# A change to a kernel

A Trainium2 kernel in raw Bass. Each change is traced through the code before it is run; then its result is given, and at the end why.

## The inputs

From the reference program:

~~~python
D_MODEL = 1024
BATCH = 1
SEQ = 1024
DEPTH = 1
CONV_WIDTH = 4
RMS_EPS = 1e-6
LRU_WIDTH = D_MODEL
LRU_HEADS = 16
LRU_HEAD_DIM = LRU_WIDTH // LRU_HEADS
LRU_C = 8.0
SSD_INNER = 2 * D_MODEL
SSD_HEAD_DIM = 64
SSD_HEADS = SSD_INNER // SSD_HEAD_DIM
SSD_GROUPS = 4
SSD_HEADS_PER_GROUP = SSD_HEADS // SSD_GROUPS
SSD_STATE = 128
SSD_CHUNK = 128
SSD_CONV_DIM = SSD_INNER + 2 * SSD_GROUPS * SSD_STATE
PEER_HEADS = 8
PEER_KEYS = 128
PEER_EXPERTS = PEER_KEYS * PEER_KEYS
PEER_TOPK = 16
PEER_QUERY_DIM = 256
PEER_HALF = PEER_QUERY_DIM // 2
PEER_TOKEN_BLOCK = 128
IN_DIM = LRU_WIDTH + SSD_INNER + SSD_CONV_DIM + SSD_HEADS + 2 * D_MODEL
kernel_name = 'hybrid_rglru_ssd_peer_block'
~~~

The reference program's inputs, by name, type and shape:

~~~text
x: float32 [1, 1024, 1024]
c: float32 [1, 1024]
w_ada: float32 [1, 1024, 6144]
b_ada: float32 [1, 6144]
norm_pre_mix: float32 [1, 1024]
norm_post_mix: float32 [1, 1024]
norm_pre_ffn: float32 [1, 1024]
norm_post_ffn: float32 [1, 1024]
w_in: float32 [1, 1024, 8224]
lru_conv_w: float32 [1, 4, 1024]
lru_conv_b: float32 [1, 1024]
lru_wa: float32 [1, 16, 64, 64]
lru_ba: float32 [1, 1024]
lru_wx: float32 [1, 16, 64, 64]
lru_bx: float32 [1, 1024]
lru_lambda: float32 [1, 1024]
ssd_conv_w: float32 [1, 4, 3072]
ssd_conv_b: float32 [1, 3072]
ssd_dt_bias: float32 [1, 32]
ssd_a_log: float32 [1, 32]
ssd_d: float32 [1, 32]
ssd_norm_w: float32 [1, 2048]
w_lru_out: float32 [1, 1024, 1024]
w_ssd_out: float32 [1, 2048, 1024]
w_o: float32 [1, 1024, 1024]
peer_wq: float32 [1, 1024, 2048]
peer_sub_keys: float32 [1, 8, 2, 128, 128]
peer_down: float32 [1, 16384, 1024]
peer_up: float32 [1, 16384, 1024]
~~~

## The kernel

This version passes the check below. Parts that the changes do not touch are left out, as marked.

~~~python
from contextlib import ExitStack
import concourse.bass as bass
from concourse import mybir
F32 = mybir.dt.float32
F32R = mybir.dt.float32r
BF16 = mybir.dt.bfloat16
U32 = mybir.dt.uint32
ALU = mybir.AluOpType
ACT = mybir.ActivationFunctionType
AX = mybir.AxisListType
P = 128
T = 1024
TB = T // P
TH = 512
D = 1024
KD = D // P
CW = 4
EPS = 1e-6
LRU_C = 8.0
SI = 2048
SH = 32
SG = 4
SHG = SH // SG
SP_ = SI // SH
XBC = SI + 2 * SG * P
COL_LRU, COL_Z, COL_XBC = 0, D, D + SI
# ... lines 27 to 43 left out
class Machine:
# ... lines 45 to 47 left out
    def sb(self, stack, name, shape, dt=F32):
        return stack.enter_context(self.nc.sbuf_tensor(name, shape, dt))
    def ps(self, stack, name, shape, dt=F32):
        return stack.enter_context(self.nc.psum_tensor(name, shape, dt))
    def kept_sem(self, name):
        return self.stack.enter_context(self.nc.semaphore(name))
    def sem(self, name):
        self.phase_sems.append(self.nc.alloc_semaphore(name))
        return self.phase_sems[-1]
# ... lines 57 to 61 left out
def vectors_and_norm(m, inp, keep):
    nc = m.nc
    with ExitStack() as st:
        rows = m.sb(st, "vec_rows", [P, 3, P])
        x_in = m.sb(st, "x_in", [P, TB, D])
        junk = m.sb(st, "square_out", [P, D])
        w_ada = m.sb(st, "w_ada_sb", [P, 4, KD, TH])
        diag = m.sb(st, "mod_diag", [P, 4, P])
        ssq = m.sb(st, "x_ssq", [P, TB])
        std = m.sb(st, "x_std", [P, TB])
        rstd = m.sb(st, "x_rstd", [P, TB])
        h_full = m.sb(st, "h_full", [P, 2, TH])
# ... lines 74 to 81 stand in the diff
        cols, mod, gate_rows = keep["cols"], keep["mod"], keep["gate_rows"]
        hT = keep["hT"]
        consts_ready = keep["consts_ready"]
# ... lines 85 to 119 left out
        with nc.Block() as block:
            @block.sync
            def _(sp):
# ... lines 123 to 136 left out
                for n in range(FIRST):
                    piece(n)
                    for t in (2 * n, 2 * n + 1):
                        sp.dma_start(x_in[:, t, :], inp["x"][0, t * P:(t + 1) * P, :]).then_inc(x_loaded[t // 2], 16)
                for g, (seg, norm) in enumerate(((2, "norm_post_mix"), (5, "norm_post_ffn"))):
                    sp.dma_start(gate_rows[:, g, :], inp["b_ada"][0, seg * D:(seg + 1) * D].partition_broadcast(P)
                                 ).then_inc(row_vecs_loaded, 16)
                    sp.dma_start(norm_rows[:, g, :], inp[norm][0].partition_broadcast(P)).then_inc(row_vecs_loaded, 16)
# ... lines 145 to 147 left out
            def _(pool):
                pool.memset(ident[:], 0.0).then_inc(consts_set, 1)
                pool.memset(tri[:], 1.0).then_inc(consts_set, 1)
                pool.memset(ones[:], 1.0).then_inc(consts_ready, 1)
                pool.memset(eps[:], EPS).then_inc(consts_ready, 1)
# ... lines 153 to 158 left out
            def _(act):
# ... lines 160 to 162 left out
                for t in range(TB):
                    act.wait_ge(x_loaded[t // 2], 32)
                    act.activation(junk[:], x_in[:, t, :], ACT.Square, accum_out=ssq[:, t:t + 1]).then_inc(ssq_ready, 1)
                    act.wait_ge(ssq_ready, t + 1)
                act.activation(std[:], ssq[:], ACT.Sqrt, bias=eps[:], scale=1.0 / D).then_inc(std_ready, 1)
                for n in range(TURNS):
                    k, half = divmod(n, 2)
                    act.wait_ge(full_ready, n + 1)
                    act.copy(hT[0][:, k, half * TH:(half + 1) * TH], h_full[:, n % 2, :]).then_inc(hi_ready, 1)
            @block.vector
            def _(dve):
# ... lines 174 to 177 left out
                dve.tensor_copy(c_wide[:], c_cols[:].unsqueeze(2).to_broadcast([P, KD, P])).then_inc(c_ready, 1)
# ... lines 179 to 181 left out
                for t in range(TB):
                    dve.tensor_scalar(x_in[:, t, :], x_in[:, t, :], rstd[:, t:t + 1], None, ALU.mult).then_inc(xn_ready, 1)
                def piece(n):
                    i, half = divmod(n, 2)
                    dve.wait_ge(piece_done, n + 1)
                    if i < 4:
                        blocks = slice(half * 4, half * 4 + 4)
                        dve.wait_ge(mod_step, 2 * n)
                        dve.tensor_tensor(diag[:], ps_r[n % 4][:].rearrange("p (a b) -> p a b", b=P),
                                          ident[:].unsqueeze(1).to_broadcast([P, 4, P]), ALU.mult).then_inc(piece_out, 1)
# ... lines 192 to 231 left out
                dve.tensor_tensor(gate_rows[:], gate_rows[:], norm_rows[:], ALU.mult).then_inc(rows_ready, 1)
            @block.tensor
            def _(pe):
                pe.wait_ge(consts_ready, 4)
                pe.wait_ge(vec_loaded, 16 * VECS)
                for t, (row, n) in enumerate(VEC_TILES):
                    if t >= 2:
                        pe.wait_ge(cols_ready, t - 1)
                    pe.transpose(ps_a[t % 2][:, 0:n], rows[0:n, t, :], ident[0:n, 0:n]).then_inc(cols_turned, 1)
# ... lines 241 to 265 left out
def pairs(eng, lo, hi, body):
    assert lo % 2 == 0 and hi % 2 == 0
    if lo == 0:
        body(0, 0)
        body(1, 1)
        lo = 2
    with eng.Fori(lo // 2, hi // 2) as p:
        body(p * 2, 0)
        body(p * 2 + 1, 1)
# ... lines 275 to 280 left out
    for sem in sems:
# ... lines 282 to 284 left out
def project_in(m, inp, keep, scratch):
    nc = m.nc
    N_LRU, N_XBC, N_Z, N_GATE = KD, XBC // P, SI // P, 2 * KD
    B_XBC = N_LRU
    B_Z = B_XBC + N_XBC
# ... lines 290 to 292 left out
    ident, hT, cols, sp_in, sp_out = keep["ident"], keep["hT"], keep["cols"], keep["sp_in"], keep["sp_out"]
    tri_, ones_ = keep["tri"][:], keep["ones"][:]
    with ExitStack() as st:
        w_raw = m.sb(st, "w_raw", [P, 2, KD, P])
        w_hi = m.sb(st, "w_hi", [P, 2, KD, P], F32R)
        w_lo = m.sb(st, "w_lo", [P, 2, KD, P], F32R)
        dt_raw = m.sb(st, "w_dt_raw", [P, KD, SH])
# ... lines 300 to 307 stand in the diff
        w_cur = m.sb(st, "lru_w_cur", [P, 2, P])
        r_, i_, a_ = (m.sb(st, n, [P, T]) for n in ("lru_r", "lru_i", "lru_a"))
        th, v_, sq, ix, hl = (m.sb(st, n, [P, T]) for n in ("lru_tanh", "lru_v", "lru_sqrt", "lru_ix", "lru_h"))
# ... lines 311 to 314 left out
        ps = [m.ps(st, f"p1_{i}", [P, 2, TH]) for i in range(2)]
        ps_g = m.ps(st, "p1_gates", [P, 2, TH])
        ps_dt = m.ps(st, "p1_dt", [P, 512])
        w_loaded = [m.sem(f"w_in_loaded{i}") for i in range(2)]
# ... lines 319 to 324 left out
        conv_step, silu_done = m.sem("conv_step"), m.sem("silu_done")
        stored = [m.sem(f"act_stored{i}") for i in range(2)]
# ... lines 327 to 331 left out
        acs_stored = m.sem("acs_stored")
        def w_in(col, j):
            return inp["w_in"][0, :, bass.ds(j * P + col, P)].rearrange("(k p) n -> p k n", p=P)
        SEGMENTS = ((0, B_XBC, COL_LRU), (B_XBC, B_Z, COL_XBC - B_XBC * P),
                    (B_Z, B_GATE, COL_Z - B_Z * P), (B_GATE, TILES, COL_GATE - B_GATE * P))
        def quads(eng, tile, lru):
            for seg in (2, 3):
                lo, hi, _ = SEGMENTS[seg]
# ... lines 340 to 344 left out
        with nc.Block() as block:
            @block.sync
            def _(sp):
                sp.dma_start(dt_raw[:], inp["w_in"][0, :, COL_DT:COL_DT + SH].rearrange("(k p) n -> p k n", p=P)
                             ).then_inc(small_loaded, 16)
                sp.dma_start(dt_bias[:], inp["ssd_dt_bias"][0].partition_broadcast(P)).then_inc(small_loaded, 16)
                sp.dma_start(a_row[:], inp["ssd_a_log"][0].partition_broadcast(P)).then_inc(a_loaded, 16)
                sp.dma_start(d_row[:], inp["ssd_d"][0].partition_broadcast(P)).then_inc(a_loaded, 16)
                def load(col):
                    def body(i, u):
                        wait_from(sp, lo_done, i - 1)
                        sp.dma_start(w_raw[:, u], w_in(col, i)).then_inc(w_loaded[u], 16)
                    return body
                pairs(sp, 0, B_XBC, load(SEGMENTS[0][2]))
                sp.wait_ge(zeroed, 1)
                for g, name in enumerate(("lru_wa", "lru_wx")):
                    for odd in range(2):
                        at = slice(64 * odd, 64 * odd + 64)
# ... lines 363 to 370 stand in the diff
                pool.memset(w_gate[:], 0.0).then_inc(zeroed, 1)
                pool.memset(pre[:, :, 0:CW - 1], 0.0).then_inc(zeroed, 1)
# ... lines 373 to 376 left out
                def cut(i, u, seg=0):
                    pool.wait_ge(w_loaded[u], of_buffer(i, u) + 16)
                    wait_from(pool, mm_done, i - 1)
                    alone(pool, pool_passed)
                    pool.tensor_copy(w_hi[:, u], w_raw[:, u]).then_inc(hi_done, 1)
                    pool.wait_ge(hi_done, i + 1)
                    pool.tensor_tensor(w_lo[:, u], w_raw[:, u], w_hi[:, u].bitcast(F32), ALU.subtract
# ... lines 384 to 451 left out
            def _(act):
# ... lines 453 to 462 left out
                def conv(i, u, seg):
                    act.wait_ge(mm_done, i + 1)
                    wait_from(act, conv_step, i * 4 - 4)
                    act.copy(pre[:, u, CW - 1:], ps[u][:].rearrange("p h n -> p (h n)")).then_inc(evac_done, 1)
                    if seg == 1:
                        act.wait_ge(conv_step, i * 4 + 4)
                        act.wait_ge(stored[u], of_buffer(i, u) + (16 - 8 * B_XBC))
                        act.activation(fin[:, u], acc[:, u], ACT.Silu).then_inc(silu_done, 1)
                        act.wait_ge(silu_done, i - B_XBC + 1)
                        act.dma_start(scratch["xbc"][bass.ds((i - B_XBC) * P, P), :], fin[:, u]).then_inc(stored[u], 16)
                def direct(i, u, seg):
                    act.wait_ge(mm_done, i + 1)
                    act.wait_ge(stored[u], of_buffer(i, u) + (16 - 8 * B_XBC))
# ... lines 476 to 479 left out
                    act.dma_start(dest[bass.ds((i - SEGMENTS[seg][0]) * P, P), :], fin[:, u]).then_inc(stored[u], 16)
                def lru(j, q):
# ... lines 482 to 499 left out
                    if q == 3:
                        act.wait_ge(scan_done, j + 2)
                        act.dma_start(scratch["y_lru"][bass.ds(j * P, P), :], hl[:]).then_inc(h_stored, 16)
                def decays():
# ... lines 504 to 506 left out
                    act.dma_start(scratch["acs"].rearrange("(q p) t -> p q t", p=P),
                                  hl[:, 0:2 * P].rearrange("p (q t) -> p q t", t=P)).then_inc(acs_stored, 16)
# ... lines 509 to 518 left out
                act.wait_ge(acs_stored, 16)
                quads(act, direct, lru)
                act.wait_ge(h_stored, 16 * (KD + 1))
                act.wait_ge(acs_stored, 16)
                for u in range(2):
                    act.wait_ge(stored[u], 8 * (TILES - B_XBC) + 16)
            @block.vector
            def _(dve):
# ... lines 527 to 550 left out
                def conv(i, u, seg):
# ... lines 552 to 556 left out
                    else:
                        dst = acc[:, u, :]
                        wait_from(dve, silu_done, j - 1)
                    dve.wait_ge(evac_done, i + 1)
                    col = lambda c: cols[:, bass.ds(j + c, 1)]
# ... lines 562 to 581 left out
                pairs(dve, B_XBC + 2, B_Z, lambda i, u: conv(i, u, 1))
                with dve.Fori(0, KD) as j:
# ... lines 584 to 587 left out
                    dve.wait_ge(sqrt_done, j + 1)
                    dve.wait_ge(ix_done, j + 2)
                    dve.tensor_tensor(v_[:], sq[:], ix[:], ALU.mult).then_inc(u_done, 1)
# ... lines 591 to 596 stand in the diff
    W = SHG * SP_
    WT = W // P
    STEPS = CH * SG
    ident, tri, ones = keep["ident"], keep["tri"], keep["ones"]
    d_row, acs_tok = keep["d_row"], keep["acs_tok"]
    by_head = lambda ap: ap.rearrange("p (c h) -> p c h", h=SH)
# ... lines 603 to 608 stand in the diff
        state = m.sb(st, "state", [P, SG, W])
        state_dec = m.sb(st, "state_dec", [P, W])
        xt = m.sb(st, "x_tok", [P, 2, W])
# ... lines 612 to 616 left out
        ell = m.sb(st, "decay_ls", [P, 2, SHG, P])
        mm_ = m.sb(st, "cb_decay", [P, 2, SHG, P])
        yo = m.sb(st, "y_tok", [P, 2, W])
        sq = m.sb(st, "y_sq", [P, 2, W])
        y_ch = m.sb(st, "y_chunk", [P, 2, SI // P, P])
        ss_all = keep["y_squares"]
        ps_x = m.ps(st, "p2_x", [P, 512])
        ps_cb = m.ps(st, "p2_cb", [P, 512])
        ps_o = m.ps(st, "p2_o", [P, 512])
# ... lines 626 to 633 stand in the diff
        state_zero = m.sem("state_zeroed")
        turned = m.sem("ssd_turned")
        off_done, state_mm, y_done, ss_done = m.sem("y_off_done"), m.sem("state_mm"), m.sem("y_done"), m.sem("ss_done")
# ... lines 637 to 642 left out
        by_tile = lambda name: scratch[name].rearrange("(k p) t -> p k t", p=P)
        def heads(ap):
            return ap.rearrange("p (h q) -> p h q", q=SP_)
# ... lines 646 to 651 stand in the diff
            return slice(n % SG * WT, n % SG * WT + WT)
        def loads(c):
            return (c + 1) // 2
        with nc.Block() as block:
            @block.sync
            def _(sp):
# ... lines 658 to 669 stand in the diff
                        sp.wait_ge(yg_done, (c - 1) * SG)
                        sp.wait_ge(ell_done, (c - 1) * SG)
                    sp.dma_start(acs[:, u], scratch["acs"][c * SH:(c + 1) * SH, :].partition_broadcast(P)
                                 ).then_inc(acs_loaded[u], 16)
                    sp.dma_start(xbc[:, u], by_tile("xbc")[:, :, at]).then_inc(loaded[u], 16)
# ... lines 675 to 680 stand in the diff
                    sp.wait_ge(y_stored[u], 8 * CH)
            @block.gpsimd
            def _(pool):
                pool.memset(state[:], 0.0).then_inc(state_zero, 1)
                pool.wait_ge(state_zero, 1)
                for n in range(STEPS):
                    v, g = n % 2, n % SG
# ... lines 688 to 698 left out
                    pool.tensor_tensor(heads(x_d[:, v]), heads(xt[:, v]),
                                       d_row[:, g * SHG:(g + 1) * SHG].unsqueeze(2).to_broadcast([P, SHG, SP_]),
# ... lines 701 to 703 left out
                    pool.tensor_tensor(heads(state_dec[:]), heads(state[:, g]), per_head(dec_chunk, n), ALU.mult
                                       ).then_inc(dec_done, 1)
            @block.tensor
            def _(pe):
# ... lines 708 to 725 stand in the diff
                    g = n % SG
                    if n == 0:
                        pe.wait_ge(state_zero, 1)
                    if n >= SG:
# ... lines 730 to 736 stand in the diff
                    pe.wait_ge(bt_done, n + 1)
                    pe.wait_ge(xdd_done, n + 1)
# ... lines 739 to 744 left out
                    for j in range(WT):
                        pe.matmul(ps_y[:, j * P:(j + 1) * P], yo[:, v, j * P:(j + 1) * P], ident[:],
                                  start=(j == 0), stop=False, is_transpose=True, skip_group_check=True)
                    pe.wait_ge(m_done, n + 1)
                    for h in range(SHG):
# ... lines 750 to 753 left out
                def squares(n):
# ... lines 755 to 757 left out
                    for j in range(WT):
                        mm = pe.matmul(ps_q[:, 0:P], ones[:], sq[:, n % 2, j * P:(j + 1) * P],
                                       start=(j == 0), stop=(j == WT - 1))
# ... lines 761 to 768 left out
                    if n >= 2:
                        squares(n - 2)
# ... lines 771 to 777 stand in the diff
                    c, g = divmod(n, SG)
                    if c == 0:
                        act.wait_ge(first_acs[g], 16)
                    else:
                        act.wait_ge(acs_loaded[c % 2], 16 * loads(c))
                    if n >= 2:
# ... lines 784 to 790 stand in the diff
                    act.activation(ell[:, n % 2], ell[:, n % 2], ACT.Exp, scale=-1.0).then_inc(ell_done, 1)
                def square_of(n):
# ... lines 793 to 795 left out
                    act.activation(sq[:, n % 2].rearrange("p (k t) -> p k t", t=P), y_ch[:, of_chunk(n), tiles(n), :],
                                   ACT.Square).then_inc(sq_done, 1)
                def keep_sum(n):
                    c, g = divmod(n, SG)
# ... lines 800 to 802 left out
                for n in range(STEPS):
# ... lines 804 to 808 left out
                    act.copy(xt[:, v], ps_x[:]).then_inc(xt_done, 1)
# ... lines 810 to 819 left out
            def _(dve):
                def add_up(n):
# ... lines 822 to 825 left out
                    dve.tensor_tensor(heads(yo[:, v]), heads(ps_o[:]), per_head(dec_out, n), ALU.mult).then_inc(yo_done, 1)
# ... lines 827 to 837 left out
                def add_state(n):
                    dve.wait_ge(state_mm, n + 1)
                    dve.wait_ge(dec_done, n + 1)
                    dve.tensor_tensor(state[:, n % SG], state_dec[:], ps_s[:], ALU.add).then_inc(state_done, 1)
# ... lines 842 to 849 left out
                def gate(n):
                    c, u = n // SG, of_chunk(n)
                    if c == 0:
                        dve.wait_ge(first_z, 16)
# ... lines 854 to 859 left out
                    dve.tensor_tensor(y_ch[:, u, tiles(n), :], ps_y[:].rearrange("p (k t) -> p k t", t=P),
                                      zc[:, u, tiles(n), :], ALU.mult).then_inc(yg_done, 1)
# ... lines 862 to 872 left out
def merge_and_mix(m, inp, keep, scratch):
    nc = m.nc
    KINDS = 1 + SI // D
    STAGES = 2 * KINDS
    TILES = STAGES * KD
    GW = SI // SG
# ... lines 879 to 892 stand in the diff
            junk = m.sb(plain, "pm_square", [P, D])
            xn = m.sb(plain, "x1_normed", [P, D])
            m.sb(plain, "wo_hi_rest", [P, KD, P])
            x1 = m.sb(plain, "x1_sb", [P, 2, D])
        wo_lo = m.sb(st, "w_o_lo", [P, KD, D], F32R)
# ... lines 898 to 918 stand in the diff
        part_done, add_done = m.sem("merge_parts"), m.sem("merge_sums")
        w_o_loaded, w_o_hi, w_o_lo = m.sem("w_o_loaded"), m.sem("w_o_hi_done"), m.sem("w_o_lo_done")
# ... lines 921 to 925 left out
        stored = [m.sem(f"pm_stored{i}") for i in range(2)]
        h_stored = [m.sem(f"h2_stored{i}") for i in range(2)]
        ADDS = 2 * (KINDS - 1) * KD
        def split(b):
            q, n = divmod(b, KD)
# ... lines 931 to 943 left out
        with nc.Block() as block:
            @block.sync
            def _(sp):
                def load_w(b):
                    q, n, half, kind = split(b)
                    w = inp["w_lru_out"][0] if kind == 0 else inp["w_ssd_out"][0, (kind - 1) * D:kind * D, :]
                    if b >= 2:
                        sp.wait_ge(lo_done, b - 1)
                    sp.dma_start(w_raw[:, b % 2], w[:, n * P:(n + 1) * P].rearrange("(k p) n -> p k n", p=P)
                                 ).then_inc(w_loaded[b % 2], 16)
                def load_gate(b):
                    q, n, half, kind = split(b)
                    if b >= 4:
                        sp.wait_ge(part_done, b - 3)
                    row = n * P + min(kind, 1) * D
                    sp.dma_start(gates[:, b % 4], scratch["gates"][row:row + P, half * TH:(half + 1) * TH]
                                 ).then_inc(g_loaded[b % 4], 16)
                def load_y(s):
                    q, n, half, kind = split(s)
                    src = scratch["y_lru"] if kind == 0 else scratch["y_ssd"]
                    row = n * P + (0 if kind == 0 else (kind - 1) * D)
                    if s >= KD + 4:
                        sp.wait_ge(y_lo_done, s - 3)
                    sp.dma_start(y_raw[:, s % 4], src[row:row + P, half * TH:(half + 1) * TH]).then_inc(y_loaded[s % 4], 16)
                def load_w_o(k):
                    if k == 0:
                        sp.wait_ge(y_lo_done, KD)
                    sp.dma_start(wo_raw[:, k, :], inp["w_o"][0, k * P:(k + 1) * P, :]).then_inc(w_o_loaded, 16)
                def load_x(t):
# ... lines 973 to 985 stand in the diff
                        load_w(b + 2)
                    for s in prepared_in(b):
                        if s + 4 < TILES:
                            load_y(s + 4)
                    if b + 4 < TILES:
                        load_gate(b + 4)
# ... lines 992 to 995 left out
                for t in range(TB):
                    sp.wait_ge(x1_done, t + 1)
                    sp.dma_start(scratch["x1"][t * P:(t + 1) * P, :], x1[:, t % 2]).then_inc(stored[t % 2], 16)
# ... lines 999 to 1001 left out
                    sp.dma_start(scratch["h2"].rearrange("(k p) t -> p k t", p=P)[:, :, t * P:(t + 1) * P],
                                 h2[:, t % 2]).then_inc(h_stored[t % 2], 16)
                for u in range(2):
                    sp.wait_ge(stored[u], 8 * TB)
                    sp.wait_ge(h_stored[u], 8 * TB)
            @block.gpsimd
            def _(pool):
                pool.memset(eps[:], EPS).then_inc(eps_set, 1)
                def cut(b):
# ... lines 1011 to 1013 left out
                    pool.tensor_tensor(w_lo[:, b % 2], w_raw[:, b % 2], w_hi[:, b % 3].bitcast(F32), ALU.subtract
                                       ).then_inc(lo_done, 1)
                def cut_w_o(k):
                    pool.wait_ge(w_o_hi, k + 1)
                    pool.tensor_tensor(wo_lo[:, k, :], wo_raw[:, k, :], wo_hi[:, k, :].bitcast(F32), ALU.subtract
# ... lines 1019 to 1023 left out
                cut_w_o(KD - 1)
            @block.scalar
            def _(act):
# ... lines 1027 to 1033 stand in the diff
                            act.wait_ge(y_loaded[s % 4], 16 * ((s - KD) // 4 + 1))
                        else:
                            act.wait_ge(y_normed, (q - 1 - half) * KD + n + 1)
# ... lines 1037 to 1040 left out
                def cut(b):
                    act.wait_ge(w_loaded[b % 2], 16 * (b // 2 + 1))
                    if b >= 3:
                        act.wait_ge(mm_done, b - 2)
                    act.copy(w_hi[:, b % 3], w_raw[:, b % 2]).then_inc(hi_done, 1)
                def roots(half):
                    p = rstd[:, :, half * TH:(half + 1) * TH]
                    act.activation(p, p, ACT.Sqrt, bias=eps[:], scale=1.0 / GW).then_inc(root_done, 1)
                def cut_w_o(k):
# ... lines 1050 to 1052 left out
                    act.copy(wo_hi[:, k, :], wo_raw[:, k, :]).then_inc(w_o_hi, 1)
                def cut_merged(t):
                    act.wait_ge(add_done, ADDS // 2 if t < TB // 2 else ADDS)
                    if t == 0:
                        act.wait_ge(y_lo_done, TILES)
                    elif t < 5:
                        act.wait_ge(mm_done, TILES)
# ... lines 1060 to 1067 stand in the diff
                for s in range(2, KD):
                    high(s)
                act.wait_ge(eps_set, 1)
# ... lines 1071 to 1085 left out
                for t in range(TB):
                    for which in range(2):
# ... lines 1088 to 1094 left out
                        act.activation(junk[:], src, ACT.Square, accum_out=stat[:, t, which, 0:1]).then_inc(ssq_done, 1)
                        act.wait_ge(ssq_done, s + 1)
                        act.activation(stat[:, t, which, 1:2], stat[:, t, which, 0:1], ACT.Sqrt, bias=eps[:],
                                       scale=1.0 / D).then_inc(std_done, 1)
# ... lines 1099 to 1109 left out
            def _(dve):
# ... lines 1111 to 1116 left out
                def norm(s):
                    q, n, half, kind = split(s)
                    if kind:
# ... lines 1120 to 1122 left out
                        dve.wait_ge(rstd_done, half * SG + group + 1)
# ... lines 1124 to 1131 left out
                def gate(b):
                    q, n, half, kind = split(b)
                    into = acc[:, n, half * TH:(half + 1) * TH]
                    dve.wait_ge(g_loaded[b % 4], 16 * (b // 4 + 1))
                    dve.wait_ge(mm_done, b + 1)
                    if kind == 0:
                        dve.tensor_tensor(into, ps[b % 2][:], gates[:, b % 4], ALU.mult).then_inc(part_done, 1)
                    else:
                        if adds_before(b):
                            dve.wait_ge(add_done, adds_before(b))
                        dve.tensor_tensor(part, ps[b % 2][:], gates[:, b % 4], ALU.mult).then_inc(part_done, 1)
# ... lines 1143 to 1163 left out
                for t in range(TB):
                    for which in range(2):
                        dve.wait_ge(std_done, 2 * t + which + 1)
                        dve.reciprocal(stat[:, t, which, 2:3], stat[:, t, which, 1:2]).then_inc(rec_done, 1)
                        dve.wait_ge(rec_done, 2 * t + which + 1)
                        if which == 0:
                            if t >= 2:
                                dve.wait_ge(stored[t % 2], 16 * (t // 2))
# ... lines 1172 to 1176 left out
                            dve.tensor_tensor(x1[:, t % 2], x1[:, t % 2], x_in[:, t % 2], ALU.add).then_inc(x1_done, 1)
                            if t + 3 < TB:
                                cut_merged(t + 3)
                        else:
                            if t >= 1:
                                dve.wait_ge(turned, t)
                            dve.tensor_scalar(xn[:], x1[:, t % 2], stat[:, t, 1, 2:3], None, ALU.mult).then_inc(xn_done, 1)
            @block.tensor
            def _(pe):
# ... lines 1186 to 1208 left out
                def mix(t):
# ... lines 1210 to 1316 left out
def queries(m, inp, keep, scratch):
    nc = m.nc
    ident, h2, x_tok = keep["ident"], keep["h2T"], keep["x_tok"]
    row_f, row_g, row_ids, chosen, iota = (keep[n] for n in ("row_f", "row_g", "row_ids", "chosen", "iota_row"))
    with ExitStack() as st:
# ... lines 1322 to 1328 left out
        w_raw = m.sb(st, "wq_raw", [P, 2, KD, P])
# ... lines 1330 to 1344 left out
        w_loaded = [m.sem(f"wq_loaded{i}") for i in range(2)]
# ... lines 1346 to 1353 left out
        with nc.Block() as block:
            @block.sync
            def _(sp):
                def load(n, u):
                    wait_from(sp, lo_done, n - 1)
                    sp.dma_start(w_raw[:, u], inp["peer_wq"][0, :, bass.ds(n * P, P)].rearrange("(k p) n -> p k n", p=P)
                                 ).then_inc(w_loaded[u], 16)
                    if isinstance(n, int) and n == 0:
                        for k in range(KD):
                            sp.dma_start(h_raw[:, k], scratch["h2"][k * P:(k + 1) * P, :]).then_inc(h_loaded[k], 16)
                        sp.dma_start(keys[:], inp["peer_sub_keys"][0].rearrange("h p k d -> k (h p) d")
                                     ).then_inc(keys_loaded, 16)
# ... lines 1366 to 1521 left out
WT = 64
PIECES = 8
def experts_down(m, inp, keep, scratch):
    nc = m.nc
    ident, h2, iota, chosen = keep["ident"], keep["h2T"], keep["iota_row"], keep["chosen"]
    x_tok, row_f, row_g, row_u, row_ids = (keep[n] for n in ("x_tok", "row_f", "row_g", "row_u", "row_ids"))
    STEPS = E1 // 2
    GRANULES = TD // QB
    IN_TILE = WT // QB
# ... lines 1531 to 1533 left out
    with ExitStack() as st:
# ... lines 1535 to 1584 left out
        def pieces_of(n):
            tiles = GRANULES // IN_TILE
# ... lines 1587 to 1591 left out
        with nc.Block() as block:
            @block.sync
            def _(sp):
                def load(n):
                    if n >= 2:
                        sp.wait_ge(turned, n - 1)
                    sp.dma_start(raw[:, n % 2], down[n]).then_inc(loaded[n % 2], 16)
# ... lines 1599 to 1801 left out
QUADS = P // 4
def experts_up(m, inp, keep, scratch, out):
    nc = m.nc
    ident, iota = keep["ident"], keep["iota_row"]
# ... lines 1806 to 1813 left out
    with ExitStack() as st:
# ... lines 1815 to 1827 left out
        acc = keep["y_acc"]
        x1 = up_raw
        stat = m.sb(st, "y_stat", [P, TB, 3])
        eps = m.sb(st, "eps6", [P, 1])
# ... lines 1832 to 1834 left out
        w_loaded = [m.sem(f"weights_loaded{i}") for i in range(2)]
# ... lines 1836 to 1847 left out
        with nc.Block() as block:
            @block.sync
            def _(sp):
# ... lines 1851 to 1860 left out
                for i, t in enumerate(FINISH):
# ... lines 1862 to 1864 left out
                    if i >= 1:
                        b = FINISH[i - 1]
                        sp.wait_ge(summed, i)
                        sp.dma_start(out[0, b * P:(b + 1) * P, :], acc[:, b, :]).then_inc(out_stored, 16)
                b = FINISH[-1]
                sp.wait_ge(summed, TB)
                sp.dma_start(out[0, b * P:(b + 1) * P, :], acc[:, b, :]).then_inc(out_stored, 16)
                sp.wait_ge(out_stored, 16 * TB)
            @block.gpsimd
            def _(pool):
                pool.memset(eps[:], EPS).then_inc(eps_set, 1)
# ... lines 1876 to 1908 left out
            def _(act):
                act.activation(coef[:], row_u[:], ACT.Gelu).then_inc(row_gelu, 1)
                def keep_rows(a):
                    act.wait_ge(quad_done, QUADS * (a + 1))
                    act.copy(acc[:, a, :], ps_r[:].rearrange("p a b -> p (a b)")).then_inc(rows_kept, 1)
# ... lines 1914 to 1931 left out
                for i, t in enumerate(FINISH):
# ... lines 1933 to 1940 left out
                    act.activation(square, acc[:, t, :], ACT.Square, accum_out=stat[:, t, 0:1]).then_inc(ssq, 1)
                    act.wait_ge(ssq, i + 1)
                    act.activation(stat[:, t, 1:2], stat[:, t, 0:1], ACT.Sqrt, bias=eps[:], scale=1.0 / D).then_inc(std, 1)
            @block.vector
            def _(dve):
# ... lines 1946 to 1955 left out
                def spread_rows(n):
                    a, i = divmod(n, QUADS)
                    col = coef_t[:, a].rearrange("p (j i) -> p j i", i=QUADS)[:, :, i:i + 1]
# ... lines 1959 to 1964 left out
                def coefs(g, j):
# ... lines 1966 to 1968 left out
                    dve.wait_ge(w_loaded[u], loads)
# ... lines 1970 to 1990 left out
                def finish(i):
                    t = FINISH[i]
                    dve.wait_ge(std, i + 1)
                    dve.reciprocal(stat[:, t, 2:3], stat[:, t, 1:2]).then_inc(rstd, 1)
# ... lines 1995 to 1999 left out
                    dve.tensor_tensor(acc[:, t, :], acc[:, t, :], x1[:, i % 2], ALU.add).then_inc(summed, 1)
# ... lines 2001 to 2071 left out
def build(nc, inp, out):
    scratch = {}
    for name, shape in (("xbc", [XBC, T]), ("z", [SI, T]), ("gates", [2 * D, T]), ("y_lru", [D, T]), ("y_ssd", [SI, T]), ("acs", [TB * SH, P]),
                        ("x1", [T, D]), ("h2", [D, T]), ("scores", [TB * PH, P, 2, PK]), ("gu", [E1, P, TD]),
                        ("w", [E1, P, TD])):
        scratch[name] = nc.dram_tensor(f"scratch_{name}", shape, F32, kind="Internal").ap()
    with ExitStack() as stack:
        m = Machine(nc, stack)
        keep = {
            "ident": m.sb(stack, "ident", [P, P]),
            "mod": m.sb(stack, "mod", [P, 4, KD]),
            "gate_rows": m.sb(stack, "gate_rows", [P, 2, D]),
            "pool_passed": m.kept_sem("pool_passed"),
            "act_passed": m.kept_sem("act_passed"),
            "dve_passed": m.kept_sem("dve_passed"),
            "consts_ready": m.kept_sem("consts_ready"),
        }
        with ExitStack() as mix:
            keep["cols"] = m.sb(mix, "cols", [P, 272])
            keep["tri"] = m.sb(mix, "tri", [P, P])
            keep["ones"] = m.sb(mix, "ones", [P, P])
            keep["sp_in"] = m.sb(mix, "softplus_in", [P, KD + TB * SH])
            keep["sp_out"] = m.sb(mix, "softplus_out", [P, KD + TB * SH])
            keep["decays"] = m.sb(mix, "decays", [P, 4, KD + TB * SH])
            for i, name in enumerate(("acs_tok", "decay_out", "decay_state", "decay_chunk")):
# ... lines 2097 to 2102 stand in the diff
                m.end_phase()
                project_in(m, inp, keep, scratch)
                m.end_phase()
            keep["y_squares"] = m.sb(mix, "y_squares", [P, SG, T])
            ssd(m, inp, keep, scratch)
            m.end_phase()
            merge_and_mix(m, inp, keep, scratch)
            m.end_phase()
        keep["y_acc"] = m.sb(stack, "y_acc", [P, TB, D])
# ... lines 2112 to 2127 left out
def kernel(**inputs):
# ... lines 2129 to 2133 left out
    arrays, inp = {}, {}
    for name in _INS:
        a = _np.ascontiguousarray(inputs[name])
        arrays[f"in_{name}_dram"] = a
        inp[name] = nc.dram_tensor(f"in_{name}_dram", a.shape, _mybir.dt.from_np(a.dtype), kind="ExternalInput").ap()
# ... lines 2139 to 2143 left out
~~~

## The check

Each version is built for the chip and then run in the instruction-level simulator with its race detector on. The run must end, and the outputs must be finite and agree with the reference within bounds. A version can fail by a data race, a semaphore race, a deadlock, NaN or inf, wrong values, a read of memory that it has not written, or a refusal by the build. The simulator fills memory that was never written with NaN and refuses most reads of bytes that still belong to an earlier tile.

## Change 1, to the kernel above

~~~diff
--- before.py
+++ after.py
@@ -74,8 +74,8 @@
         mult1 = m.sb(st, "mult1", [P, KD])
         eps = m.sb(st, "eps0", [P, 1])
         c_cols = m.sb(st, "c_cols", [P, KD])
-        c_wide = m.sb(st, "c_wide", [P, KD, P])
-        norm_rows = m.sb(st, "norm_rows", [P, 2, D])
+        c_wide = keep["shared"][:, 0:D].rearrange("p (k t) -> p k t", t=P)
+        norm_rows = keep["shared"][:, D:3 * D].rearrange("p (g d) -> p g d", d=D)
         ps_a = [m.ps(st, f"p0_a{i}", [P, 512]) for i in range(4)]
         ps_r = [m.ps(st, f"p0_r{i}", [P, TH]) for i in range(4)]
         ident, tri, ones = keep["ident"], keep["tri"], keep["ones"]
@@ -300,8 +300,8 @@
         dt_hi = m.sb(st, "w_dt_hi", [P, KD, SH], F32R)
         dt_lo = m.sb(st, "w_dt_lo", [P, KD, SH], F32R)
         dt_bias = m.sb(st, "dt_bias", [P, SH])
-        pre = m.sb(st, "conv_in", [P, 2, CW - 1 + T])
-        acc = m.sb(st, "conv_out", [P, 2, T])
+        pre = keep["shared"][:, 0:2 * (CW - 1 + T)].rearrange("p (u t) -> p u t", u=2)
+        acc = keep["shared"][:, 2 * (CW - 1 + T):].rearrange("p (u t) -> p u t", u=2)
         fin = m.sb(st, "act_out", [P, 2, T])
         xl = m.sb(st, "lru_x", [P, KD, T])
         w_gate = m.sb(st, "lru_w", [P, 2, KD, P])
@@ -363,8 +363,17 @@
                         sp.dma_start(w_gate[at, g, :, at],
                                      inp[name][0].rearrange("(j two) a b -> two a j b", two=2)[odd]
                                      ).then_inc(small_loaded, 16)
-                for lo, hi, col in SEGMENTS[1:]:
+                for lo, hi, col in SEGMENTS[1:3]:
                     pairs(sp, lo, hi, load(col))
+                sp.wait_ge(silu_done, N_XBC)
+                for u in range(2):
+                    sp.wait_ge(stored[u], 8 * N_XBC + 16)
+                sp.wait_ge(acs_stored, 16)
+                sp.dma_start(chunk0(keep), scratch["xbc"].rearrange("(k p) t -> p k t", p=P)[:, :, 0:P]
+                             ).then_inc(keep["chunk0_loaded"], 16)
+                sp.dma_start(acs0(keep), scratch["acs"][0:SHG, :].partition_broadcast(P)).then_inc(keep["acs0_loaded"], 16)
+                lo, hi, col = SEGMENTS[3]
+                pairs(sp, lo, hi, load(col))
             @block.gpsimd
             def _(pool):
                 ahead(pool, ix_done)
@@ -591,6 +600,13 @@
                     dve.wait_ge(u_done, j + 2)
                     dve.wait_ge(h_stored, j * 16 + 16)
                     dve.tensor_tensor_scan(hl[:], a_[:], v_[:], 0.0, ALU.mult, ALU.add).then_inc(scan_done, 1)
+def chunk0(keep):
+    return keep["shared"][:, 0:XBC].rearrange("p (k t) -> p k t", t=P)
+def acs0(keep):
+    return keep["shared"][:, XBC:XBC + SHG * P].rearrange("p (h t) -> p h t", t=P)
+def merge_inputs(keep):
+    w, gates = keep["shared"][:, 0:2 * D], keep["shared"][:, 2 * D:4 * D]
+    return w.rearrange("p (u k n) -> p u k n", u=2, n=P), gates.rearrange("p (a t) -> p a t", t=TH)
 def ssd(m, inp, keep, scratch):
     nc = m.nc
     CH = T // P
@@ -603,6 +619,7 @@
     dt_all = by_head(keep["sp_out"][:, KD:])
     dec_out, dec_state, dec_chunk = (by_head(keep[n][:, KD:]) for n in ("decay_out", "decay_state", "decay_chunk"))
     with ExitStack() as st:
+        keep["y_first"] = y_first = m.sb(st, "y_first", [P, KD, TH])
         xbc = m.sb(st, "xbc_chunk", [P, 2, XBC // P, P])
         zc = m.sb(st, "z_chunk", [P, 2, SI // P, P])
         acs = m.sb(st, "acs_rows", [P, 2, SH, P])
@@ -626,8 +643,7 @@
         ps_s = m.ps(st, "p2_s", [P, 512])
         ps_y = m.ps(st, "p2_y", [P, 512])
         ps_q = m.ps(st, "p2_q", [P, 512])
-        first_loaded = [m.sem(f"first_group_loaded{g}") for g in range(SG)]
-        first_acs = [m.sem(f"first_acs_loaded{g}") for g in range(SG)]
+        first_acs = [keep["acs0_loaded"]] + [m.sem(f"first_acs_loaded{g}") for g in range(1, SG)]
         first_z = m.sem("first_z_loaded")
         loaded = [m.sem(f"chunk_loaded{i}") for i in range(2)]
         acs_loaded = [m.sem(f"acs_loaded{i}") for i in range(2)]
@@ -646,6 +662,11 @@
         def per_head(ap, n):
             c, g = divmod(n, SG)
             return ap[:, c, g * SHG:(g + 1) * SHG].unsqueeze(2).to_broadcast([P, SHG, SP_])
+        def chunk(n):
+            return xbc[:, n // SG % 2] if n >= SG else chunk0(keep)
+        def falls(n, h):
+            c, g = divmod(n, SG)
+            return acs[:, c % 2, g * SHG + h, :] if n else acs0(keep)[:, h, :]
         def of_chunk(n):
             return (n // SG) % 2
         def tiles(n):
@@ -658,12 +679,17 @@
                 def store(c):
                     sp.wait_ge(yg_done, c * SG + SG)
                     sp.dma_start(by_tile("y_ssd")[:, :, c * P:(c + 1) * P], y_ch[:, c % 2]).then_inc(y_stored[c % 2], 16)
-                for g in range(SG):
-                    sp.dma_start(xbc[:, 0, tiles(g)], by_tile("xbc")[:, tiles(g), 0:P]).then_inc(first_loaded[g], 16)
-                    sp.dma_start(xbc[:, 0, SI // P + g:XBC // P:SG], by_tile("xbc")[:, SI // P + g:XBC // P:SG, 0:P]
-                                 ).then_inc(first_loaded[g], 16)
-                    if g == 0:
-                        sp.dma_start(zc[:, 0], by_tile("z")[:, :, 0:P]).then_inc(first_z, 16)
+                def load_merge():
+                    w, gates = merge_inputs(keep)
+                    for n in range(KD):
+                        sp.dma_start(y_first[:, n], scratch["y_lru"][n * P:(n + 1) * P, 0:TH]
+                                     ).then_inc(keep["y_first_loaded"], 16)
+                    for b in range(2):
+                        sp.dma_start(w[:, b], inp["w_lru_out"][0][:, b * P:(b + 1) * P].rearrange("(k p) n -> p k n", p=P)
+                                     ).then_inc(keep["wo_loaded"][b], 16)
+                    for b in range(4):
+                        sp.dma_start(gates[:, b], scratch["gates"][b * P:(b + 1) * P, 0:TH]).then_inc(keep["gates_loaded"][b], 16)
+                sp.dma_start(zc[:, 0], by_tile("z")[:, :, 0:P]).then_inc(first_z, 16)
                 for c in range(1, CH):
                     at, u = slice(c * P, (c + 1) * P), c % 2
                     if c >= 2:
@@ -675,6 +701,8 @@
                     sp.dma_start(zc[:, u], by_tile("z")[:, :, at]).then_inc(loaded[u], 16)
                     if c >= 2:
                         store(c - 2)
+                    if c == 3:
+                        load_merge()
                 store(CH - 2)
                 store(CH - 1)
                 for u in range(2):
@@ -708,18 +736,18 @@
                 def turn(n):
                     c, g = divmod(n, SG)
                     u = c % 2
-                    if c == 0:
-                        pe.wait_ge(first_loaded[g], 32)
-                    elif g == 0:
+                    if n == 0:
+                        pe.wait_ge(keep["chunk0_loaded"], 16)
+                    elif c and g == 0:
                         pe.wait_ge(loaded[u], 32 * loads(c))
                     if n >= 1:
                         pe.wait_ge(xt_done, n)
                     for j in range(WT):
-                        pe.transpose(ps_x[:, j * P:(j + 1) * P], xbc[:, u, g * WT + j, :], ident[:])
+                        pe.transpose(ps_x[:, j * P:(j + 1) * P], chunk(n)[:, g * WT + j, :], ident[:])
                     if n >= 1:
                         pe.wait_ge(cb_kept, n)
                         pe.wait_ge(bt_done, n)
-                    b_tile, c_tile = xbc[:, u, SI // P + g, :], xbc[:, u, SI // P + SG + g, :]
+                    b_tile, c_tile = chunk(n)[:, SI // P + g, :], chunk(n)[:, SI // P + SG + g, :]
                     pe.matmul(ps_cb[:, 0:P], b_tile, c_tile, start=True, stop=True, skip_group_check=True)
                     pe.transpose(ps_cb[:, P:2 * P], b_tile, ident[:]).then_inc(turned, 1)
                 def offset(n):
@@ -730,7 +758,7 @@
                         pe.wait_ge(state_done, n - SG + 1)
                     if n >= 1:
                         pe.wait_ge(yo_done, 2 * n - 1)
-                    pe.matmul(ps_o[:], xbc[:, of_chunk(n), SI // P + SG + g, :], state[:, g], start=True, stop=True
+                    pe.matmul(ps_o[:], chunk(n)[:, SI // P + SG + g, :], state[:, g], start=True, stop=True
                               ).then_inc(off_done, 1)
                 def multiply(n):
                     v = n % 2
@@ -771,7 +799,7 @@
                 squares(STEPS - 1)
             @block.scalar
             def _(act):
-                for g in range(SG):
+                for g in range(1, SG):
                     act.dma_start(acs[:, 0, g * SHG:(g + 1) * SHG],
                                   scratch["acs"][g * SHG:(g + 1) * SHG, :].partition_broadcast(P)).then_inc(first_acs[g], 16)
                 def decay(n):
@@ -784,7 +812,7 @@
                         act.wait_ge(m_done, n - 1)
                     for h in range(SHG):
                         at = KD + c * SH + g * SHG + h
-                        fall = act.activation(ell[:, n % 2, h, :], acs[:, c % 2, g * SHG + h, :], ACT.Relu,
+                        fall = act.activation(ell[:, n % 2, h, :], falls(n, h), ACT.Relu,
                                               bias=acs_tok[:, at:at + 1], scale=-1.0)
                     fall.then_inc(fall_done, 1)
                     act.wait_ge(fall_done, n + 1)
@@ -879,14 +907,8 @@
     DH = D // 2
     ident, cols, mod, gate_rows, rstd = (keep[n] for n in ("ident", "cols", "mod", "gate_rows", "y_squares"))
     with ExitStack() as st:
-        acc = m.sb(st, "merged", [P, KD, T])
-        wo_hi = m.sb(st, "w_o_hi", [P, KD, D], F32R)
-        y_odd = m.sb(st, "y_odd", [P, 2, KD, TH], F32R)
-        w_raw = m.sb(st, "wo_raw", [P, 2, KD, P])
-        gates = m.sb(st, "gates_sb", [P, 4, TH])
         part = keep["decays"][:].rearrange("p a b -> p (a b)")[:, 0:TH]
-        stat = m.sb(st, "pm_stat", [P, TB, 2, 3])
-        eps = m.sb(st, "eps2", [P, 1])
+        w_raw, gates = merge_inputs(keep)
         with ExitStack() as plain:
             wo_raw = m.sb(plain, "w_o_raw", [P, KD, D])
             y_raw = m.sb(plain, "y_raw", [P, 4, TH])
@@ -898,21 +920,24 @@
         spare = m.sb(st, "merged_part", [P, 2, KD, P], F32R)
         w_hi = m.sb(st, "wo_hi", [P, 3, KD, P], F32R)
         w_lo = m.sb(st, "wo_lo", [P, 2, KD, P], F32R)
+        acc = m.sb(st, "merged", [P, KD, T])
+        wo_hi = m.sb(st, "w_o_hi", [P, KD, D], F32R)
+        y_odd = m.sb(st, "y_odd", [P, 2, KD, TH], F32R)
+        stat = m.sb(st, "pm_stat", [P, TB, 2, 3])
+        eps = m.sb(st, "eps2", [P, 1])
         y_even = wo_hi[:].rearrange("p k d -> p (k d)").rearrange("p (a k t) -> p a k t", a=2, t=TH)
         y_hi = (y_even[:, 0], y_odd[:, 0])
         y_lo = (y_even[:, 1], y_odd[:, 1])
-        first_raw = wo_raw[:].rearrange("p k (b t) -> p (k b) t", t=TH)
+        first_raw = keep["y_first"]
         odd = y_odd[:].rearrange("p a k t -> p a (k t)").rearrange("p a (s k t) -> p a s k t", k=KD, t=P)
         block_of = [spare[:]] + [odd[:, :, s] for s in range(4)]
-        x_in = w_raw[:].rearrange("p u k n -> p u (k n)")
-        h2 = gates[:].rearrange("p (u a) t -> p u (a t)", u=2).rearrange("p u (k t) -> p u k t", t=P)
+        x_in = w_raw.rearrange("p u k n -> p u (k n)")
+        h2 = gates.rearrange("p (u a) t -> p u (a t)", u=2).rearrange("p u (k t) -> p u k t", t=P)
         ps = [m.ps(st, f"p3_{j}", [P, TH]) for j in range(2)]
         ps_o = [m.ps(st, f"p3b_o{i}", [P, 2, DH]) for i in range(2)]
         ps_t = m.ps(st, "p3b_t", [P, 2, 4, P])
-        first_loaded = [m.sem(f"y_first_loaded{i}") for i in range(KD)]
         y_loaded = [m.sem(f"y_loaded{i}") for i in range(4)]
-        w_loaded = [m.sem(f"wo_loaded{i}") for i in range(2)]
-        g_loaded = [m.sem(f"gates_loaded{i}") for i in range(4)]
+        w_loaded, g_loaded = keep["wo_loaded"], keep["gates_loaded"]
         eps_set, root_done, rstd_done = m.sem("eps2_set"), m.sem("y_root_done"), m.sem("y_rstd_done")
         y_normed, y_hi_done, y_lo_done = m.sem("y_normed"), m.sem("y_hi_done"), m.sem("y_lo_done")
         hi_done, lo_done, mm_done = m.sem("wo_hi_done"), m.sem("wo_lo_done"), m.sem("merge_mm")
@@ -973,13 +998,8 @@
                     if t < 2:
                         sp.wait_ge(lo_done, TILES)
                     sp.dma_start(x_in[:, t % 2], inp["x"][0, t * P:(t + 1) * P, :]).then_inc(x_loaded[t % 2], 16)
-                for n in range(KD):
-                    sp.dma_start(first_raw[:, n], scratch["y_lru"][n * P:(n + 1) * P, 0:TH]).then_inc(first_loaded[n], 16)
-                load_w(1)
                 for s in range(KD, KD + 4):
                     load_y(s)
-                for b in range(4):
-                    load_gate(b)
                 ys = iter(range(KD + 4, TILES))
                 for b in range(TILES):
                     if b + 2 < TILES:
@@ -1027,7 +1047,7 @@
                 def high(s):
                     q, n, half, kind = split(s)
                     if s < KD:
-                        act.wait_ge(first_loaded[n], 16)
+                        act.wait_ge(keep["y_first_loaded"], 16 * KD)
                         src = first_raw[:, n]
                     else:
                         if kind == 0:
@@ -1060,8 +1080,6 @@
                     else:
                         act.wait_ge(o_done, t - 4)
                     act.copy(block_of[slot(t)][:, 0], acc[:, :, t * P:(t + 1) * P]).then_inc(mg_hi, 1)
-                act.dma_start(w_raw[:, 0], inp["w_lru_out"][0][:, 0:P].rearrange("(k p) n -> p k n", p=P)
-                              ).then_inc(w_loaded[0], 16)
                 high(0)
                 high(1)
                 cut(0)
@@ -2097,6 +2115,11 @@
                 keep[name] = keep["decays"][:, i]
             keep["d_row"] = m.sb(mix, "d_row", [P, SH])
             keep["a_row"] = m.sb(mix, "a_row", [P, SH])
+            keep["shared"] = m.sb(mix, "shared", [P, 2 * (CW - 1 + 2 * T)])
+            keep["chunk0_loaded"], keep["acs0_loaded"] = m.kept_sem("chunk0_loaded"), m.kept_sem("acs0_loaded")
+            keep["y_first_loaded"] = m.kept_sem("y_first_loaded")
+            keep["wo_loaded"] = [m.kept_sem(f"wo_loaded{i}") for i in range(2)]
+            keep["gates_loaded"] = [m.kept_sem(f"gates_loaded{i}") for i in range(4)]
             with ExitStack() as project:
                 keep["hT"] = [m.sb(project, "hT_hi", [P, KD, T], F32R), m.sb(project, "hT_lo", [P, KD, T], F32R)]
                 vectors_and_norm(m, inp, keep)
~~~

### Trace

1. Hunks in order.
   - 74: `c_wide` and `norm_rows` become views of `keep["shared"]`.
   - 300: `pre` and `acc` become views of it.
   - 363: SP in `project_in` waits on `silu_done`, `stored`, `acs_stored`, loads chunk 0 and acs rows into `shared`, then loads the gate segment.
   - 591: helpers `chunk0`, `acs0`, `merge_inputs`.
   - 603 to 784: `ssd` gets `y_first`, loses `first_loaded`, reads chunk 0 through `chunk(n)` and `falls(n, h)`, and prefetches merge inputs at c == 3.
   - 879 to 1060: `merge_and_mix` reorders allocations, takes `w_raw`, `gates` and `first_raw` from the prefetch, and drops the matching loads and semaphores.
   - 2097: `shared` and nine kept semaphores.

2. Extents of `shared`. Its row is 2 * (3 + 2048) = 4102 elements.
   - `c_wide` 0:1024, `norm_rows` 1024:3072.
   - `pre` 0:2054, `acc` 2054:4102, which is 2 * 1024.
   - `chunk0` 0:3072 (24 tiles of 128), `acs0` 3072:4096 (8 * 128).
   - Merge weights 0:2048 = 2 * 8 * 128, gates 2048:4096 = 4 * 512.

   Every view fits its shape. All are F32 at 4-byte steps along one row, and partitions stay in dim 0, as the Trainium skill's SBUF page demands.

3. Space, in bytes per partition. The base without `y_squares` is 512 + 128 + 8192 + 1088 + 512 + 512 + 1056 + 1056 + 4224 + 128 + 128 + 16408 = 33944.
   - First phase: plus hT 65536, rows 1536, x_in 32768, junk 4096, w_ada 65536, diag 2048, statistics 96, h_full 4096, and 68 for `mult1`, `eps`, `c_cols`. The sum is 209724, under about 208 KiB (the SBUF page's usable size), with about 3.1 KB for padding.
   - Merge: base with `y_squares` 50328, plus the 60 KiB overlay, plus 96 KiB for `acc`, `wo_hi`, `y_odd`, plus 196, giving 210268. The old order gave 210244, so this grows by 24 bytes and fits.
   - `ssd`: printed buffers are 24 + 16 + 32 + 8 + 2 + 4 + 8 + 8 + 4 + 4 + 16 = 126 KiB, plus `y_first` 16384 and the base 50328, giving 195736. Lines 612 to 616 are left out and may take up to about 17,000. Three 4 KiB token buffers and two small ones would fit, but this total cannot be formed.

4. Can the chunk 0 load overwrite `pre` or `acc` while still in use? N_XBC = 24. ACT's last xbc tile is i = 31: it waits `conv_step` 4 * 31 + 4 = 128, so the taps have finished reading `pre`, then `act.activation(fin[:, u], acc[:, u], ACT.Silu).then_inc(silu_done, 1)` is increment 24. Earlier Silu instructions have their own increments, and ACT is a strict FIFO. `sp.wait_ge(silu_done, N_XBC)` therefore covers both buffers, including `acc[:, 1]` under `acs0`. If `direct` also raises `silu_done`, that comes later in ACT's order. Whether lines 476 to 499 touch `pre` or `acc` is not printed.

5. Is xbc in DRAM by then? For i = 8 the store guard is `of_buffer(8, 0) + 16 - 64` = 16 if `of_buffer` is 16 per turn of a buffer, so `stored[u]` starts from 16; the final wait `8 * (TILES - B_XBC) + 16` agrees. Twelve xbc stores per buffer add 192, and SP waits 8 * 24 + 16 = 208. Before each refill ACT waits for the previous store of that buffer, so only one DMA per semaphore is in flight and 208 means all twelve landed. `acs_stored` at 16 is the one acs store.

6. Could SP's new waits starve something? They come after z loads, the last of which waits on `lo_done` for nearly all z tiles. Pool cutting that far needs PE, and PE needs ACT's evacuations, so ACT is already in `quads`. ACT reaches `quads` only past `act.wait_ge(acs_stored, 16)`, and its xbc stores need no gate tile. The gate loads then follow with the same index and `lo_done` wait. No cycle appears.

7. The chunk 0 and acs loads may finish in the next phase. Their semaphores come from `kept_sem`, outside `phase_sems`. `turn(0)` waits `chunk0_loaded` 16 before PE's first read; n = 1..3 follow on the same queue, since one DMA carries all 24 tiles. `decay(0)` waits `first_acs[0]`, which is `acs0_loaded`. For n = 1..3, `acs[:, 0]` is filled by ACT's `range(1, SG)` loop, with `first_acs[g]` waited. At n = 4 the branch `elif c and g == 0` waits `loaded[1]` 32; at n = 8, `loaded[0]` 32, with xbc and z of c = 2 as its only increments. At n = 28, c = 7, `loads` is 4, so 128 on `loaded[1]`, which c = 1, 3, 5, 7 supply. All counts hold.

8. Does the prefetch overwrite chunk 0 too early? `load_merge` runs at c == 3, after `sp.wait_ge(yg_done, 8)`, `ell_done` 8 and `store(1)`, which waits `yg_done` 8. Eight gated outputs mean `multiply(7)` is finished. Its input passes through `yo` of step 7 from `offset(7)`, and PE matmuls complete in program order, so `turn(3)` and `offset(3)` have read `chunk0`. ACT's `decay(0)` read of `acs0` precedes `ell_done` 1. The region is free; DRAM sources `y_lru` and `gates` were drained by the end waits on `h_stored` and `stored`.

9. `y_first` outlives its stack. Is `first_raw` sound in merge? It is the first buffer in `ssd`'s stack, and `wo_raw` is now the first in merge's, both directly above `y_squares`. It covers the first 16 KiB, the bytes the old `first_raw[:, 0:8]` held, at 2 KiB per tile. Names used after their stack closes already occur with `x1` and `y_raw` from `plain`. The first writer of those bytes in merge is `load_w_o(0)`, behind `sp.wait_ge(y_lo_done, KD)`.

10. The reorder must preserve the overlay: `plain` runs 32 + 8 + 4 + 4 + 4 + 8 = 60 KiB, and `wo_lo` 32, `spare` 8, `w_hi` 12, `w_lo` 8 are also 60. `acc`, `wo_hi`, `y_odd` start beyond both, so none falls on `plain` buffers.

11. Counts in merge. `y_first_loaded` gets 8 * 16 and `high` waits 16 * KD = 128, the full sum, so the DMA page's warning on shared semaphores does not bite. `wo_loaded[0]` and `[1]` hold 16 each from b = 0, 1; `cut(0)` waits 16; `load_w(2)` waits `lo_done` 1 and raises to 32, which `cut(2)` expects. `gates_loaded[b]` serves b = 0..3 at 16, then `load_gate(4)` follows `part_done` 1. Prefetched tiles match `split`: kind 0, half 0, n = b. Removed loads had no other printed waits. `x_in` and `h2` are contiguous regroupings.

12. Weighing: no printed line breaks order, count or extent. The riskiest new access is the prefetch over `chunk0` and `acs0`, closed by `sp.wait_ge(yg_done, (c - 1) * SG)` and the `ell_done` wait beside it. The remaining doubt is `ssd` space and hidden readers of the first chunk. The forecast is a pass.

Verdict before the run: it passes the check (chance of passing: 85 in 100).

### Result

The version passed the check. It also gave the right result on a Trainium2 chip.

## Why change 1 passed

A near version read memory that it had not written, or went out of bounds:

~~~text
RuntimeError: Attempt to read data for sbuf tensor w_o_raw (id: 69) accessed memory that's potentially conflicting with
  - y_first (line 49, 
~~~

From that version to this one:

~~~diff
--- before.py
+++ after.py
@@ -620,5 +620,5 @@
     dec_out, dec_state, dec_chunk = (by_head(keep[n][:, KD:]) for n in ("decay_out", "decay_state", "decay_chunk"))
     with ExitStack() as st:
-        y_first = m.sb(st, "y_first", [P, KD, TH])
+        keep["y_first"] = y_first = m.sb(st, "y_first", [P, KD, TH])
         xbc = m.sb(st, "xbc_chunk", [P, 2, XBC // P, P])
         zc = m.sb(st, "z_chunk", [P, 2, SI // P, P])
@@ -929,5 +929,5 @@
         y_hi = (y_even[:, 0], y_odd[:, 0])
         y_lo = (y_even[:, 1], y_odd[:, 1])
-        first_raw = wo_raw[:].rearrange("p k (b t) -> p (k b) t", t=TH)
+        first_raw = keep["y_first"]
         odd = y_odd[:].rearrange("p a k t -> p a (k t)").rearrange("p a (s k t) -> p a s k t", k=KD, t=P)
         block_of = [spare[:]] + [odd[:, :, s] for s in range(4)]
~~~

The version holds because the prefetched `y_lru` tiles are read through the tensor that wrote them. In `ssd`, `load_merge` writes `y_first[:, n]`; in `merge_and_mix`, `first_raw = keep["y_first"]` makes `high(s)` read that tensor, after the full `y_first_loaded` count of 16 * 8 = 128.

The near version kept `y_first` local and left `first_raw` a rearranged view of `wo_raw`. Nothing writes those bytes under `w_o_raw` before `high` reads them. Its message refuses a read of `w_o_raw` that potentially conflicts with `y_first`; the reading instruction, likely an `act` copy in `high`, is not named. The deciding rule is the stated check together with the message: the simulator refuses most reads, under another name, of bytes last written under an earlier tile.

The addresses would agree: both tensors are the first in their stacks above `y_squares`, so on a chip the near version would likely read the same data (not run).

The other reuse, merge inputs over `chunk0` and `acs0`, is ordered by `sp.wait_ge(yg_done, (c - 1) * SG)`, which is 8 at c == 3, and the matching `ell_done` wait.

The trace in hindsight. The forecast was right. Step 9 reached the deciding place: `y_first` covers the first 8 * 2 KiB of `wo_raw`, and `load_w_o(0)` waits `y_lo_done` 8. It argued by address and by `x1` and `y_raw` outliving `plain`, without naming what the near run shows, that the tensor name itself decides. Step 12 ranked the overwrite of `chunk0` above it.

Recounts agree: 209724 and 210268 bytes, 208 on `stored`, 128 on `loaded[1]`.

Steps 3, 4, 5 and 11 rested partly on left-out lines: 612 to 616, 476 to 499, the body of `of_buffer`, the body of `split`. The pass settles for the simulator the `ssd` space and the readers of the first chunk; the correct chip result is reported separately.

To carry over. When a prefetch moves a load into an earlier phase and a later tensor overlays the same bytes, check that the later read goes through the tensor that was written, and that the overlaying tensor's first write waits for those reads.
